# First-window schedule: second-half column scaling moved to GpSimd, with projection pieces and ScalarE copies reordered

A Trainium2 kernel in raw Bass, reviewed for correctness before it was run.

## The reference

~~~python
import math
import jax, jax.numpy as jnp
from jax import lax
import numpy as np
D_MODEL = 1024
BATCH = 1
SEQ = 256
DEPTH = 2
N_MIXERS = 3
N_ATTN_LAYERS = len(range(0, DEPTH, N_MIXERS))
N_CONV_LAYERS = len(range(1, DEPTH, N_MIXERS))
N_SGU_LAYERS = len(range(2, DEPTH, N_MIXERS))
ATTN_HEADS = 8
ATTN_HEAD_DIM = D_MODEL // (2 * ATTN_HEADS)
Q_BLOCK = 128
REL_BUCKETS = 32
REL_MAX_DIST = 128
CONV_WIDTH = 3
SGU_CHUNK = 128
SGU_GROUPS = 8
SGU_GROUP_DIM = D_MODEL // SGU_GROUPS
PEER_HEADS = 8
PEER_NKEYS = 128
PEER_EXPERTS = PEER_NKEYS * PEER_NKEYS
PEER_KEY_DIM = 256
PEER_HALF = PEER_KEY_DIM // 2
PEER_TOPK = 16
PEER_TOKEN_BLOCK = 128
EPS = 1e-6
kernel_name = "hybrid_diffattn_shortconv_gmlp_peer"
F32 = jnp.float32
def rmsnorm(x, g):
    xf = x.astype(F32)
    y = xf * lax.rsqrt(jnp.mean(xf * xf, axis=-1, keepdims=True) + EPS)
    return (y * g.astype(F32)).astype(x.dtype)
def rel_bucket(dist):
    n = jnp.maximum(dist, 0)
    max_exact = REL_BUCKETS // 2
    nf = jnp.maximum(n, 1).astype(F32)
    large = max_exact + (jnp.log(nf / max_exact) / math.log(REL_MAX_DIST / max_exact)
                         * (REL_BUCKETS - max_exact)).astype(jnp.int32)
    large = jnp.minimum(large, REL_BUCKETS - 1)
    return jnp.where(n < max_exact, n, large)
def lambda_init_fn(layer_idx):
    return 0.8 - 0.6 * math.exp(-0.3 * layer_idx)
def diff_attention(h, w_qkv, q_gain, k_gain, lam_q1, lam_k1, lam_q2, lam_k2, sub_gain, w_o,
                   rel_bias, lam_init):
    B, S, D = h.shape
    H, DH = ATTN_HEADS, ATTN_HEAD_DIM
    qkv = h @ w_qkv
    q = rmsnorm(qkv[..., :D].reshape(B, S, H, 2, DH), q_gain)
    k = rmsnorm(qkv[..., D:2 * D].reshape(B, S, H, 2, DH), k_gain)
    v = qkv[..., 2 * D:].reshape(B, S, H, 2 * DH)
    lam = (jnp.exp(jnp.sum(lam_q1.astype(F32) * lam_k1.astype(F32)))
           - jnp.exp(jnp.sum(lam_q2.astype(F32) * lam_k2.astype(F32))) + lam_init)
    scale = DH ** -0.5
    pos = jnp.arange(S, dtype=jnp.int32)
    outs = []
    for blk in range(S // Q_BLOCK):
        start = blk * Q_BLOCK
        end = start + Q_BLOCK
        dist = pos[start:end, None] - pos[None, :end]
        bias = jnp.transpose(rel_bias[rel_bucket(dist)], (2, 0, 1)).astype(F32)
        logits = (jnp.einsum('bqhmd,bkhmd->bhmqk', q[:, start:end], k[:, :end]).astype(F32) * scale
                  + bias[None, :, None])
        logits = jnp.where(dist >= 0, logits, -jnp.inf)
        p = jax.nn.softmax(logits, axis=-1)
        attn = (p[:, :, 0] - lam * p[:, :, 1]).astype(v.dtype)
        outs.append(jnp.einsum('bhqk,bkhe->bqhe', attn, v[:, :end]))
    o = jnp.concatenate(outs, axis=1)
    o = rmsnorm(o, sub_gain) * (1.0 - lam_init)
    return o.reshape(B, S, D) @ w_o
def short_conv(h, w_in, conv_w, w_out):
    D = h.shape[-1]
    bcx = h @ w_in
    b_gate, c_gate, xin = bcx[..., :D], bcx[..., D:2 * D], bcx[..., 2 * D:]
    z = c_gate * xin
    zc = lax.conv_general_dilated(z, conv_w[:, None, :].astype(z.dtype), window_strides=(1,),
                                  padding=[(CONV_WIDTH - 1, 0)],
                                  dimension_numbers=('NWC', 'WIO', 'NWC'),
                                  feature_group_count=D)
    return (b_gate * zc) @ w_out
def spatial_gating_mlp(h, w_in, v_gain, w_s, b_s, w_out):
    B, S, D = h.shape
    z = jax.nn.gelu(h @ w_in)
    u, v = z[..., :D], rmsnorm(z[..., D:], v_gain)
    v = v.reshape(B, S // SGU_CHUNK, SGU_CHUNK, SGU_GROUPS, SGU_GROUP_DIM)
    mask = jnp.tril(jnp.ones((SGU_CHUNK, SGU_CHUNK), dtype=bool))
    w = jnp.where(mask[None], w_s, 0.0).astype(v.dtype)
    sv = (jnp.einsum('gts,bnsgc->bntgc', w, v)
          + jnp.transpose(b_s, (1, 0))[None, None, :, :, None])
    return (u * sv.reshape(B, S, D)) @ w_out
def peer_ffn(h, w_q, sub_keys, u_tab, v_tab):
    B, S, D = h.shape
    T = B * S
    xt = h.reshape(T, D)
    q = (xt @ w_q).reshape(T, PEER_HEADS, 2, PEER_HALF)
    s = jnp.einsum('thpd,hpkd->thpk', q, sub_keys).astype(F32)
    s_top, i_top = lax.top_k(s, PEER_TOPK)
    cand = (s_top[:, :, 0, :, None] + s_top[:, :, 1, None, :]).reshape(T, PEER_HEADS, -1)
    cand_idx = (i_top[:, :, 0, :, None] * PEER_NKEYS + i_top[:, :, 1, None, :]).reshape(T, PEER_HEADS, -1)
    best, pos = lax.top_k(cand, PEER_TOPK)
    idx = jnp.take_along_axis(cand_idx, pos, axis=-1)
    gates = jax.nn.softmax(best, axis=-1)
    def expert_block(args):
        xb, ib, gb = args
        act = jnp.einsum('chkd,cd->chk', u_tab[ib], xb)
        act = (jax.nn.gelu(act.astype(F32)) * gb).astype(xb.dtype)
        return jnp.einsum('chk,chkd->cd', act, v_tab[ib])
    nb = T // PEER_TOKEN_BLOCK
    out = lax.map(expert_block, (xt.reshape(nb, PEER_TOKEN_BLOCK, D),
                                 idx.reshape(nb, PEER_TOKEN_BLOCK, PEER_HEADS, PEER_TOPK),
                                 gates.reshape(nb, PEER_TOKEN_BLOCK, PEER_HEADS, PEER_TOPK)))
    return out.reshape(B, S, D)
def setup_inputs(seed: int = 0) -> dict:
    key = jax.random.key(seed)
    ks = iter(jax.random.split(key, 32))
    D = D_MODEL
    NA, NC, NS = N_ATTN_LAYERS, N_CONV_LAYERS, N_SGU_LAYERS
    DH = ATTN_HEAD_DIM
    def nrm(shape, scale):
        return jax.random.normal(next(ks), shape, F32) * scale
    return {
        "x": nrm((BATCH, SEQ, D), 1.0),
        "rel_bias": nrm((REL_BUCKETS, ATTN_HEADS), 0.5),
        "norm_mix": 1.0 + nrm((DEPTH, D), 0.02),
        "norm_ffn": 1.0 + nrm((DEPTH, D), 0.02),
        "attn_w_qkv": nrm((NA, D, 3 * D), D ** -0.5),
        "attn_q_gain": 1.0 + nrm((NA, DH), 0.02),
        "attn_k_gain": 1.0 + nrm((NA, DH), 0.02),
        "attn_lam_q1": nrm((NA, DH), 0.1),
        "attn_lam_k1": nrm((NA, DH), 0.1),
        "attn_lam_q2": nrm((NA, DH), 0.1),
        "attn_lam_k2": nrm((NA, DH), 0.1),
        "attn_sub_gain": 1.0 + nrm((NA, 2 * DH), 0.02),
        "attn_w_o": nrm((NA, D, D), D ** -0.5),
        "conv_w_in": nrm((NC, D, 3 * D), D ** -0.5),
        "conv_w": nrm((NC, CONV_WIDTH, D), CONV_WIDTH ** -0.5),
        "conv_w_out": nrm((NC, D, D), D ** -0.5),
        "sgu_w_in": nrm((NS, D, 2 * D), D ** -0.5),
        "sgu_v_gain": 1.0 + nrm((NS, D), 0.02),
        "sgu_w_s": nrm((NS, SGU_GROUPS, SGU_CHUNK, SGU_CHUNK), SGU_CHUNK ** -0.5),
        "sgu_b_s": 1.0 + nrm((NS, SGU_GROUPS, SGU_CHUNK), 0.02),
        "sgu_w_out": nrm((NS, D, D), D ** -0.5),
        "peer_w_q": nrm((DEPTH, D, PEER_HEADS * PEER_KEY_DIM), D ** -0.5),
        "peer_keys": nrm((DEPTH, PEER_HEADS, 2, PEER_NKEYS, PEER_HALF), PEER_HALF ** -0.5),
        "peer_u": nrm((DEPTH, PEER_EXPERTS, D), D ** -0.5),
        "peer_v": nrm((DEPTH, PEER_EXPERTS, D), 0.25),
    }
def reference(x, rel_bias, norm_mix, norm_ffn,
              attn_w_qkv, attn_q_gain, attn_k_gain, attn_lam_q1, attn_lam_k1, attn_lam_q2,
              attn_lam_k2, attn_sub_gain, attn_w_o,
              conv_w_in, conv_w, conv_w_out,
              sgu_w_in, sgu_v_gain, sgu_w_s, sgu_b_s, sgu_w_out,
              peer_w_q, peer_keys, peer_u, peer_v):
    h = x
    for i in range(DEPTH):
        m, j = i % N_MIXERS, i // N_MIXERS
        hn = rmsnorm(h, norm_mix[i])
        if m == 0:
            y = diff_attention(hn, attn_w_qkv[j], attn_q_gain[j], attn_k_gain[j],
                               attn_lam_q1[j], attn_lam_k1[j], attn_lam_q2[j], attn_lam_k2[j],
                               attn_sub_gain[j], attn_w_o[j], rel_bias, lambda_init_fn(i))
        elif m == 1:
            y = short_conv(hn, conv_w_in[j], conv_w[j], conv_w_out[j])
        else:
            y = spatial_gating_mlp(hn, sgu_w_in[j], sgu_v_gain[j], sgu_w_s[j], sgu_b_s[j],
                                   sgu_w_out[j])
        h = h + y
        h = h + peer_ffn(rmsnorm(h, norm_ffn[i]), peer_w_q[i], peer_keys[i], peer_u[i], peer_v[i])
    return h
_drawn_inputs = setup_inputs
def setup_inputs(seed=0):
    import zlib
    import numpy as np
    out = dict(_drawn_inputs(seed))
    spreads = {}
    factors = {'attn_lam_q2': 2.799, 'attn_lam_k2': 5.201, 'attn_lam_k1': 2.87}
    for name, (base, spread) in spreads.items():
        noise = np.random.default_rng([zlib.crc32(name.encode()), seed]).standard_normal(out[name].shape)
        drawn = base * np.exp(spread * noise) if base else spread * noise
        out[name] = __import__('jax').numpy.asarray(drawn.astype(out[name].dtype))
    for name, factor in factors.items():
        out[name] = (out[name] * factor).astype(out[name].dtype)
    return out
~~~

## The kernel before

This version passed the check below.

Parts that the change does not touch are left out, as marked.

~~~python
import math
from contextlib import ExitStack
import numpy as np
import concourse.bass as bass
from concourse import mybir
F32 = mybir.dt.float32
U32 = mybir.dt.uint32
ALU = mybir.AluOpType
ACT = mybir.ActivationFunctionType
AX = mybir.AxisListType
P = 128
D = 1024
SEQ = 256
DEPTH = 2
KT = D // P
HEADS = 8
DH = 64
BUCKETS = 32
MAX_DIST = 128
PH = 8
TOPK = 16
NKEYS = 128
EXPERTS = NKEYS * NKEYS
SLOTS = PH * TOPK
RING = 8
SPLIT = 2
WINDOWS = DEPTH * (SEQ // P)
ALL = WINDOWS * SLOTS
CHUNK = 512
EPS = 1e-6
LAM_INIT = 0.8 - 0.6 * math.exp(-0.3 * 0)
LOW = -3.0e38
MASKED = -1.0e30
# ... lines 34 to 41 left out
CONSTS = {}
# ... lines 43 to 45 left out
CONST_COLUMNS = sum(size for _, size in CONSTS.values())
# ... lines 47 to 49 left out
AT = (
# ... lines 51 to 63 left out
SECOND_HEAD = 0
FIRST_NORM = 8
LATE_RANK_PROJECT = {1: 0, 2: 25, 3: 50}
RANK_AT = {(1, 2): 133, (1, 3): 149}
HALF = KT // 2
RANK_PIECES = {(0, 1): 2, (0, 2): 2, (0, 3): 1, (1, 0): 2}
LATE_IN_PROJECT = {2: 9, 1: 17, 5: 33, 3: 41}
SHARED = {(1, "in", 0), (1, "in", 4), (1, "in", 5), (1, "out", 0), (1, "wq", 3),
          (3, "in", 2), (3, "in", 3), (3, "in", 5), (3, "out", 0), (3, "out", 1), (3, "wq", 2), (3, "wq", 3)}
PARTS = 2
DEEP = KT // PARTS
WARM = 3
# ... lines 76 to 103 left out
def build(nc, consts, x_rows, x_cols, bias_rows, ffn_rows, w_qkv, w_o, conv_w_in, conv_w_out, peer_w_q, peer_keys, peer_uv, out):
    with ExitStack() as ctx:
        def sb(name, shape, dt=F32):
            return ctx.enter_context(nc.sbuf_tensor(name, shape, dt))
        def psum(name):
            return ctx.enter_context(nc.psum_tensor(name, [P, 512], F32))
        def sem(name):
            return ctx.enter_context(nc.semaphore(name))
# ... lines 112 to 176 left out
        def pool_of(name, banks=None):
            return Pool(banks or [psum(f"{name}0"), psum(f"{name}1")], [sem(f"{name}_written{i}") for i in range(2)],
                        [sem(f"{name}_read{i}") for i in range(2)])
        pp, tt, ss, ff = pool_of("pp"), pool_of("tt"), pool_of("ss"), pool_of("ff", acc)
        x_in = [sem("x_in0"), sem("x_in1")]
        x_cols_in = [sem("x_cols_in0"), sem("x_cols_in1")]
        x_first_in = sem("x_first_in")
        const_in = sem("const_in")
        bias_in = sem("bias_in")
        gain_in = sem("gain_in")
        keys_in = sem("keys_in")
        w_in = {place: sem(f"w_in{place}") for place in range(2, 11)}
        holes_in = sem("holes_in")
        w_first_in = [sem(f"w_first_in{i}") for i in range(4)]
        w_second_in = sem("w_second_in")
        warm_ready = sem("warm_ready")
        part_in = [sem(f"part_in{i}") for i in range(PARTS)]
        part_used = sem("part_used")
        v_first_used = sem("v_first_used")
        x_scaled = sem("x_scaled")
        mix_scaled = sem("mix_scaled")
        ffn_scaled = sem("ffn_scaled")
        h_ready = sem("h_ready")
        h_finished = sem("h_finished")
        gains_made = sem("gains_made")
        lam_sum = sem("lam_sum")
        lam_exp = sem("lam_exp")
        q_normed = sem("q_normed")
        k_normed = sem("k_normed")
        logit_max = sem("logit_max")
        exps = sem("exps")
        attn_ready = sem("attn_ready")
        y_ready = sem("y_ready")
        yT_ready = sem("yT_ready")
        z_ready = sem("z_ready")
        score_used = sem("score_used")
# ... lines 213 to 230 left out
        STREAM = 0
        places = {STREAM: stream[:, :], 6: spare[:, :], 7: kept[:, 0, :], 8: kept[:, 1, :], 9: kept_work, 10: ring[:, 6:8, :].rearrange("p r d -> p (r d)")}
        HOLES = 11
# ... lines 234 to 239 left out
        loads = [(0, "in", 0, 4), (0, "in", 2, 5), (0, "in", 1, STREAM), (0, "in", 3, 3), (0, "in", 4, 2), (0, "in", 5, 7),
                 (0, "out", 0, 8), (0, "out", 1, STREAM), (0, "wq", 0, 5), (1, "in", 2, HOLES), (1, "in", 1, 9), (0, "wq", 1, STREAM)]
        loads += [(0, "wq", 2, STREAM), (1, "in", 3, STREAM), (0, "wq", 3, 7),
                  (1, "out", 1, STREAM), (1, "wq", 0, STREAM), (1, "wq", 1, STREAM), (1, "wq", 2, STREAM)]
        loads += [(2, "in", 2, 6), (2, "out", 0, 8), (2, "in", 4, STREAM), (2, "in", 3, 7), (2, "out", 1, 9), (2, "in", 5, 10), (2, "in", 0, STREAM),
                  (2, "in", 1, STREAM), (2, "wq", 0, STREAM), (2, "wq", 1, STREAM)]
        loads += [(3, "in", 4, STREAM), (2, "wq", 2, 6), (2, "wq", 3, 7), (3, "in", 0, STREAM), (3, "in", 1, STREAM),
                  (3, "wq", 0, STREAM), (3, "wq", 1, STREAM)]
        held_at = {}
        for place in (*places, HOLES):
            for i, load in enumerate(load for load in loads if load[3] == place):
                held_at[load[:3]] = place, i
        FIRST_ROWS, LATER_ROWS = (2, 3, 6, 7, 4, 5, 0, 1), (2, 3, 4, 5, 0, 1)
# ... lines 253 to 273 left out
        def weights(n, what, c, k):
# ... lines 275 to 277 left out
            return places[place][:, k * CHUNK:(k + 1) * CHUNK]
        def copied(eng, pool, *keys):
            for key in keys:
                eng.wait_ge(pool.read_sem(key), pool.times(key) + 1)
# ... lines 282 to 285 left out
        def _(pe):
# ... lines 287 to 291 left out
            def wait_weights(n, what, c, k):
# ... lines 293 to 304 left out
                elif k == 0:
                    pe.wait_ge(w_in[place], 16 * (before + 1))
            def project_part(pool, n, what, c, src, ks, columns=slice(0, CHUNK), part=""):
                width = columns.stop - columns.start
                key = (n, what + part, c)
# ... lines 310 to 323 left out
            def transpose4(key, tiles):
# ... lines 325 to 327 left out
                t.then_inc(tt.written_sem(key), 1)
            def tiles(src, first, count=4):
                return [src[:, (first + j) * P:(first + j + 1) * P] for j in range(count)]
            def turn_qk(n, what, c):
# ... lines 332 to 346 left out
            def mix_values(n, c):
                copied(pe, tt, *((n, "attn", 2 * c + kb) for kb in range(n + 1)))
                for m in range(n + 1):
                    copied(pe, ff if m and c == 0 else pp, (m, "in", 4 + c))
                bank = take(values_pool(n), (n, "values", c))
                for i in range(4):
# ... lines 353 to 366 left out
            def turn_queries(n, c, part="", js=range(2)):
                copied(pe, pp, (n, "wq" + part, c))
                transpose4((n, "qt" + part, c), tiles(query_rows(n, c), 2 * js[0], 2 * len(js)))
            def score_keys(n, c, part="", js=range(2)):
                pe.wait_ge(keys_in, 16 * (n // 2 + 1))
                copied(pe, tt, (n, "qt" + part, c))
                key = (n, "score" + part, c)
                bank = take(ss, key)
# ... lines 375 to 377 left out
            def front():
                low, high, every = range(4), range(4, KT), range(KT)
                pe.wait_ge(warm_ready, 1)
                for _ in range(WARM):
                    nc.tensor.matmul(acc[0][:, :], diag[:, 0, :], diag[:, 0:4, :].rearrange("p a t -> p (a t)"), start=True, stop=True)
                pe.wait_ge(const_in, 16)
                pe.wait_ge(x_scaled, 1)
                bank = take(pp, (0, "in", 0))
                for k in every:
                    if k < 3:
                        pe.wait_ge(w_first_in[k], 16)
                    if k == 4:
                        pe.wait_ge(x_scaled, 2)
                        pe.wait_ge(w_first_in[3], 16)
                    if k == 6:
                        pe.wait_ge(w_in[4], 16)
                    mm = nc.tensor.matmul(bank[:, :], xT[:, k, :], weights(0, "in", 0, k), start=(k == 0), stop=(k == KT - 1))
                mm.then_inc(pp.written_sem((0, "in", 0)), 1)
                project_part(pp, 0, "in", 2, xT, every)
                project_part(pp, 0, "in", 1, xT, every)
                turn_qk(0, "q", 0)
                turn_qk(0, "k", 0)
                project_part(pp, 0, "in", 3, xT, range(0, 3))
                copied(pe, tt, (0, "q", 0), (0, "k", 0))
                logits(0, 0)
                project_part(pp, 0, "in", 3, xT, range(3, 6))
                logits(0, 1)
                project_part(pp, 0, "in", 3, xT, range(6, KT))
                turn_qk(0, "q", 1)
                project_part(pp, 0, "in", 4, xT, every)
                turn_qk(0, "k", 1)
                project_part(pp, 0, "in", 5, xT, range(0, 2))
                copied(pe, tt, (0, "q", 1), (0, "k", 1))
                logits(0, 2)
                turn_attention(0, 0, 0)
                project_part(pp, 0, "in", 5, xT, range(2, 3))
                logits(0, 3)
                mix_values(0, 0)
                project_part(pp, 0, "in", 5, xT, range(3, KT))
                pe.wait_ge(x_scaled, 3)
                project_part(ff, 1, "in", 0, xT1, range(0, 2))
                turn_y(0, 0)
                project_part(ff, 1, "in", 0, xT1, range(2, 3))
                copied(pe, tt, (0, "y", 0))
                project_part(pp, 0, "out", 0, yT, range(0, 2))
                turn_attention(0, 1, 0)
                project_part(pp, 0, "out", 0, yT, range(2, 3))
                mix_values(0, 1)
                project_part(pp, 0, "out", 0, yT, range(3, 4))
                project_part(pp, 0, "out", 1, yT, low)
                project_part(ff, 1, "in", 0, xT1, range(3, 4))
                turn_y(0, 1)
                project_part(ff, 1, "in", 0, xT1, range(4, 5))
                copied(pe, tt, (0, "y", 1))
                project_part(pp, 0, "out", 0, yT, high)
                project_part(pp, 0, "out", 1, yT, range(4, 6))
                turn_h(0, "f", 0)
                project_part(pp, 0, "out", 1, yT, range(6, KT))
                copied(pe, tt, (0, "f", 0))
                project_part(pp, 0, "wq", 0, xT, low, slice(0, 256), "a")
                turn_h(0, "f", 1)
                project_part(ff, 1, "in", 0, xT1, range(5, 6))
                copied(pe, tt, (0, "f", 1))
                project_part(pp, 0, "wq", 0, xT, high, slice(0, 256), "a")
                project_part(ff, 1, "in", 0, xT1, range(6, 7))
                turn_queries(0, 0, "a", range(0, 1))
                project_part(ff, 1, "in", 0, xT1, range(7, KT))
                score_keys(0, 0, "a", range(0, 1))
                project_part(pp, 0, "wq", 0, xT, every, slice(256, 512), "b")
                project_part(ff, 1, "in", 4, xT1, range(0, 2))
                turn_queries(0, 0, "b", range(1, 2))
                project_part(ff, 1, "in", 4, xT1, range(2, 4))
                score_keys(0, 0, "b", range(1, 2))
                project_part(ff, 1, "in", 4, xT1, range(4, KT))
            def rank(n, c, at):
                if n and c == 0:
                    for half in range(2):
                        yield at + HALF * half
                        copied(pe, tt, (n, "f", half))
                        yield from project(pp, n, "wq", c, xT, at + HALF * half, range(HALF * half, HALF * (half + 1)))
                else:
                    yield from project(pp, n, "wq", c, xT, at)
                yield at + 10
                turn_queries(n, c)
                yield at + 12
                score_keys(n, c)
            def late(c):
                yield from rank(0, c, LATE_RANK_PROJECT[c])
            def late_input(c):
                yield from project(pp, 1, "in", c, xT1, LATE_IN_PROJECT[c])
            def turn_late(what, c):
                yield steady_of(1)[f"{what}{c}"]
                turn_qk(1, what, c)
            def attention(c):
                at = steady_of(1)
                for pair in (2 * c, 2 * c + 1):
                    yield at[f"logits{c}"] + 2 * (pair - 2 * c)
                    if pair == 2 * c:
                        copied(pe, tt, (1, "q", c), (1, "k", c))
                    logits(1, pair)
                for kb in range(2):
# ... lines 479 to 485 left out
            def output(n):
                at = steady_of(n)
                for half in range(2):
                    for c in range(2):
                        yield at[f"out{c}{half}"]
                        if c == 0 and n == 1:
                            copied(pe, tt, (1, "y", half))
                        elif c == 0:
                            pe.wait_ge(yT_ready, 2 * (n - 2) + half + 1)
# ... lines 495 to 500 left out
            def experts(n, c):
                yield from rank(n, c, steady_of(n)[f"wq{c}"])
            def gated_input(n):
                at = steady_of(n)
# ... lines 505 to 552 left out
        def _(sp):
            def matrix_of(n, what, c):
                return {"in": in_dram[n // 2], "out": out_w_dram[n // 2], "wq": peer_w_q[n // 2]}[what][c]
            def last_reader(n, what, c):
                if (n + 1, what, c) in SHARED:
                    n = n + 1
                return n, "wqb" if (n, what, c) == (0, "wq", 0) else what, c
            def load_first():
                place, columns = places[held(0, "in", 0)[0]], matrix_of(0, "in", 0)
                sp.dma_start(xT[:, 0:4, :].rearrange("p k t -> p (k t)"), x_cols[0][:, 0:4 * P]).then_inc(x_first_in, 16)
                for k in range(2):
                    sp.dma_start(place[:, k * CHUNK:(k + 1) * CHUNK], columns[:, k * CHUNK:(k + 1) * CHUNK]).then_inc(w_first_in[k], 16)
                sp.dma_start(xT[:, 4:KT, :].rearrange("p k t -> p (k t)"), x_cols[0][:, 4 * P:]).then_inc(x_cols_in[0], 16)
                sp.dma_start(place[:, 2 * CHUNK:4 * CHUNK], columns[:, 2 * CHUNK:4 * CHUNK]).then_inc(w_first_in[2], 16)
                sp.dma_start(place[:, 4 * CHUNK:6 * CHUNK], columns[:, 4 * CHUNK:6 * CHUNK]).then_inc(w_first_in[3], 16)
# ... lines 568 to 571 left out
            def load_stream(n, what, c, before, previous):
                size = DEEP * CHUNK
                for part in range(PARTS):
                    if previous is not None and part < PARTS - 1:
                        sp.wait_ge(part_used, (PARTS - 1) * (before - 1) + part + 1)
                    elif previous is not None:
# ... lines 578 to 585 left out
            for n, what, c, place in loads:
# ... lines 587 to 590 left out
                elif (n, what, c) not in ((0, "in", 0), (0, "in", 2)):
# ... lines 592 to 597 left out
                        written(sp, values_pool(1), (1, "values", 1))
                    elif place == 10:
                        sp.wait_ge(v_used, max(s for s in range(ALL) if row_of[s] in (6, 7)) + 1)
                    sp.dma_start(places[place], matrix_of(n, what, c)).then_inc(w_in[place], 16)
                if (n, what, c) == (0, "wq", 1):
                    written(sp, pp, (0, "out", 1))
                    load_holes(holes[0:2], matrix_of(1, "in", 2))
                previous[place] = n, what, c
            for b in range(2):
                for c in range(2 - b):
                    sp.wait_ge(h_finished, 2 * (2 + b) + c + 1)
                    sp.dma_start(out_dram[b][:, c * CHUNK:(c + 1) * CHUNK], h[:, b, c * CHUNK:(c + 1) * CHUNK]).then_inc(out_done, 16)
            sp.wait_ge(out_done, 64)
        @block.gpsimd
        def _(pool):
            for n in range(WINDOWS):
                for k in range(SLOTS):
                    s = n * SLOTS + k
                    if s == 0:
                        pool.wait_ge(idx_ready, 1)
                    elif s == TOPK // 2:
                        pool.wait_ge(idx_ready, 2)
                    elif k % TOPK == 0:
                        pool.wait_ge(idx_ready, s // TOPK + 2)
                    if s < RING:
                        if ring_at(s) < 2:
                            written(pool, ff, (1, "in", 4))
                        elif ring_at(s) < 4:
                            written(pool, pp, (0, "in", 3))
                        elif ring_at(s) < 6:
                            written(pool, ff, (1, "in", 0))
                        else:
                            written(pool, pp, (0, "wqb", 0))
                    else:
                        pool.wait_ge(v_used, row_before[s] + 1)
                    dst, landed, _ = slot(s)
                    at = s % (2 * SLOTS)
                    if s < ALL - SPLIT:
                        nc.gpsimd.indirect_dma_start(dst, None, uv_dram, bass.IndirectOffsetOnAxis(idx[:, at:at + 1], 0)).then_inc(landed, 16)
                    else:
                        last = s - ALL + SPLIT
                        nc.gpsimd.indirect_dma_start(dst[:, 0:D], None, half_dram, bass.IndirectOffsetOnAxis(idx_last[:, 0, last:last + 1], 0)).then_inc(landed, 16)
            for s in range(ALL - SPLIT, ALL):
                dst, _, _ = slot(s)
                last = s - ALL + SPLIT
                nc.gpsimd.indirect_dma_start(dst[:, D:], None, half_dram, bass.IndirectOffsetOnAxis(idx_last[:, 1, last:last + 1], 0)).then_inc(v_last_in[s - ALL], 16)
        @block.scalar
        def _(act):
            def copy(pool, key, dst, scale=1.0):
                written(act, pool, key)
                width = 1
                for size in dst.shape[1:]:
                    width *= size
                src = pool.bank(key)[:, 0:width]
                if len(dst.shape) == 3:
                    src = src.rearrange("p (a c) -> p a c", a=dst.shape[1])
                nc.scalar.activation(dst, src, ACT.Copy, scale=scale).then_inc(pool.read_sem(key), 1)
            def copy_scaled(key, dst, columns):
                written(act, tt, key)
                for j in range(4):
                    ins = nc.scalar.activation(dst[:, j, :], tt.bank(key)[:, j * P:(j + 1) * P], ACT.Copy, scale=columns[:, j:j + 1])
                ins.then_inc(tt.read_sem(key), 1)
            def copy_in(pool, n, c):
                if n < 2:
                    dst = mixed_rows(n, c) if c < 4 else vrows[:, n, (c - 4) * CHUNK:(c - 3) * CHUNK]
                else:
                    dst = rows[:, c % 2 * CHUNK:(c % 2 + 1) * CHUNK]
                act.wait_ge(mix_scaled, n + 1)
                copy(pool, (n, "in", c), dst, scale_mix[:, n:n + 1])
            def copy_qk(n, what, c):
                if what == "q":
                    copy(tt, (n, "q", c), qTa[:, 4 * c:4 * c + 4, :], gains[:, 0:1])
                else:
                    copy(tt, (n, "k", c), kTh[:, n, 4 * c:4 * c + 4, :], qk_gain[:, 1:2])
            def exponentials(n, c, first, count):
                nk = (n + 1) * P
                at = c * P if n == 0 else 0
                act.wait_ge(logit_max, 2 * n + c + 1)
                for i in range(first, first + count):
                    nc.scalar.activation(ex[:, i, at:at + nk], ex[:, i, at:at + nk], ACT.Exp, bias=mx[:, c, i:i + 1],
                                         accum_out=sums[:, c, i:i + 1]).then_inc(exps, 1)
            def copy_attention(n, c, kb):
                copy(tt, (n, "attn", 2 * c + kb), aT[:, kb, :, :])
            def copy_values(n, c):
                copy(values_pool(n), (n, "values", c), rows[:, c * CHUNK:(c + 1) * CHUNK])
            def copy_y(n, c):
                copy(tt, (n, "y", c), yT[:, 4 * c:4 * c + 4, :], gains[:, 1:2])
            def copy_f(n, c):
                if n and c == 0:
                    written(act, pp, (n - 1, "wq", 3))
                first = n // 2 * KT + 4 * c
                copy_scaled((n, "f", c), xT[:, 4 * c:4 * c + 4, :], gain_ffn[:, first:first + 4])
            def copy_queries(n, c, part="", js=range(2)):
                act.wait_ge(ffn_scaled, n + 1)
                dst = query_rows(n, c)[:, 256 * js[0]:256 * js[0] + 256 * len(js)]
                copy(pp, (n, "wq" + part, c), dst, scale_ffn[:, n:n + 1])
            def copy_turned(n, c, part="", js=range(2)):
                copy(tt, (n, "qt" + part, c), qT[:, 2 * js[0]:2 * js[0] + 2 * len(js), :])
            def copy_scores(n, c, part="", js=range(2)):
# ... lines 697 to 699 left out
                written(act, ss, key)
                first, last = 2 * js[0], 2 * js[0] + 2 * len(js)
                src = ss.bank(key)[:, first * P:last * P].rearrange("p (a c) -> p a c", c=P)
                nc.scalar.activation(score[:, c % 2, first:last, :], src, ACT.Copy).then_inc(ss.read_sem(key), 1)
            def exponential_gates(n, c, js=range(2)):
                act.wait_ge(best_ready, PH * n + 2 * c + js[-1] + 1)
                nc.scalar.activation(best_e[:, js[0]:js[-1] + 1, :], best_e[:, js[0]:js[-1] + 1, :], ACT.Exp).then_inc(best_exp, len(js))
            def front():
                act.dma_start(const[:, :], consts).then_inc(const_in, 16)
                act.wait_ge(w_first_in[0], 16)
                act.dma_start(h[:, 0, :], x_rows[0]).then_inc(x_in[0], 16)
                act.wait_ge(lam_sum, 2)
                nc.scalar.activation(lam_s[:, :], lam_s[:, :], ACT.Exp).then_inc(lam_exp, 1)
                act.wait_ge(w_in[5], 16)
                act.dma_start(bias[:, :, :], bias_rows).then_inc(bias_in, 16)
                copy_in(pp, 0, 0)
                act.dma_start(xT1.rearrange("p k t -> p (k t)"), x_cols[1]).then_inc(x_cols_in[1], 16)
                act.dma_start(h[:, 1, :], x_rows[1]).then_inc(x_in[1], 16)
                copy_in(pp, 0, 2)
                act.dma_start(xf[:, 0, :], ffn_rows[0:1, :].partition_broadcast(P)).then_inc(gain_in, 16)
                act.dma_start(keysT[:, :, :].rearrange("p a k -> p (a k)"), peer_keys[0]).then_inc(keys_in, 16)
                copy_in(pp, 0, 1)
                act.wait_ge(gains_made, 1)
                copy_qk(0, "q", 0)
                copy_qk(0, "k", 0)
                copy_in(pp, 0, 3)
                copy_qk(0, "q", 1)
                exponentials(0, 0, 0, 8)
                copy_in(pp, 0, 4)
                copy_qk(0, "k", 1)
                copy_attention(0, 0, 0)
                copy_values(0, 0)
                exponentials(0, 1, 0, 8)
                copy_in(pp, 0, 5)
                copy_y(0, 0)
                copy_attention(0, 1, 0)
                copy_values(0, 1)
                copy_y(0, 1)
                written(act, pp, (0, "in", 5))
                copy_f(0, 0)
                copy_f(0, 1)
                copy_queries(0, 0, "a", range(0, 1))
                copy_turned(0, 0, "a", range(0, 1))
                copy_scores(0, 0, "a", range(0, 1))
                copy_in(ff, 1, 0)
                copy_queries(0, 0, "b", range(1, 2))
                copy_turned(0, 0, "b", range(1, 2))
                copy_scores(0, 0, "b", range(1, 2))
                exponential_gates(0, 0, range(0, 1))
                copy_in(ff, 1, 4)
            def rank(n, c, at):
                yield at + 8
# ... lines 752 to 766 left out
            def turn_late(what, c):
                yield steady_of(1)[f"{what}{c}"] + 1
                copy_qk(1, what, c)
            def attention(c):
                at = steady_of(1)
# ... lines 772 to 779 left out
            def turn_mixed(c):
                yield steady_of(1)[f"y{c}"] + 1
                copy_y(1, c)
            def output(n):
                at = steady_of(n)
# ... lines 785 to 845 left out
        def _(dve):
            done = [0]
            def link(ins):
                done[0] += 1
                ins.then_inc(dve_step, 1)
                dve.wait_ge(dve_step, done[0])
            def rsqrt_of_mean(count, dim, y):
# ... lines 853 to 867 left out
            first_junk = ring[:, 2, 0:D]
            def sum_squares(b, squares=qTa[:, :, :].rearrange("p k t -> p (k t)")):
                link(nc.vector.tensor_tensor_reduce(squares, h[:, b, :], h[:, b, :], 1.0, 0.0, ALU.mult, ALU.add, total[:, :]))
            def square_groups(src3, count, dim, sq):
                sq = sq.rearrange("p (c d) -> p c d", d=dim)
                link(nc.vector.tensor_tensor(sq, src3, src3, ALU.mult))
                link(nc.vector.tensor_reduce(stat[:, 0:count], sq, AX.X, ALU.add))
            def scale_for_mixer(n):
                if n < 2:
                    sum_squares(n, first_junk if n else scratch[:, 0:D])
                else:
                    sum_squares(n % 2)
                yield
                rsqrt_of_mean(1, D, scale_mix[:, n:n + 1])
                dve.sem_inc(mix_scaled, 1)
            def scale_columns(dst, b, first, last):
                gain = gain_mix[:, first:last].unsqueeze(2).to_broadcast([P, last - first, P])
                link(nc.vector.tensor_tensor(dst[:, first:last, :], dst[:, first:last, :], gain, ALU.mult))
                dve.sem_inc(x_scaled, 1)
            def prepare_gains():
                link(nc.vector.tensor_scalar(gains[:, 0:1], qk_gain[:, 0:1], DH ** -0.5, None, ALU.mult))
                link(nc.vector.tensor_scalar(gains[:, 1:2], sub_gain, 1.0 - LAM_INIT, None, ALU.mult))
                dve.sem_inc(gains_made, 1)
                for i in range(2):
                    pair = lam4[:, 2 * i, :]
                    link(nc.vector.tensor_tensor(pair, pair, lam4[:, 2 * i + 1, :], ALU.mult))
                    link(nc.vector.tensor_reduce(lam_s[:, i:i + 1], pair, AX.X, ALU.add))
                    dve.sem_inc(lam_sum, 1)
            def prepare_lambda():
                dve.wait_ge(lam_exp, 1)
                link(nc.vector.tensor_tensor(neg_lam[:, :], lam_s[:, 1:2], lam_s[:, 0:1], ALU.subtract))
                link(nc.vector.tensor_scalar(neg_lam[:, :], neg_lam[:, :], -LAM_INIT, None, ALU.add))
            def norm_qk(pool, n, c):
                copied(dve, pool, (n, "in", c))
                src = mixed_rows(n, c).rearrange("p (c d) -> p c d", d=DH)
                if (n, c) == (1, 3):
                    written(dve, tt, (1, "attn", 1))
                square_groups(src, 8, DH, rows[:, 0:CHUNK] if n == 1 and c < 3 else scratch[:, 0:CHUNK])
                yield
                rsqrt_of_mean(8, DH, root[:, 0:8])
                yield
                link(nc.vector.tensor_tensor(src, src, root[:, 0:8].unsqueeze(2).to_broadcast([P, 8, DH]), ALU.mult))
                dve.sem_inc(q_normed if c < 2 else k_normed, 1)
            def add_bias(n, bank_no):
# ... lines 912 to 1042 left out
            def first_head():
# ... lines 1044 to 1049 left out
                shape = [P, half, half]
                link(nc.vector.tensor_tensor(few.rearrange("p (a c) -> p a c", c=half), top[:, 0, 0:half].unsqueeze(2).to_broadcast(shape),
                                             top[:, 1, 0:half].unsqueeze(1).to_broadcast(shape), ALU.add))
                whole(top8([few], [best[:, 0, 0:half]], [pos[:, 0, 0:half]]))
                first_indices(0, half, 3)
                for j in range(2):
                    ins = nc.vector.match_replace(rows2[j], top[:, j, 0:half], rows2[j], LOW)
                link(ins)
                whole(top8(rows2, [top[:, k, half:TOPK] for k in range(2)], [top_i[:, k, half:TOPK] for k in range(2)]))
                link(nc.vector.tensor_copy(top_f[:, 0:2, half:TOPK], top_i[:, 0:2, half:TOPK]))
                shape = [P, TOPK, TOPK]
                link(nc.vector.tensor_tensor(cand[:, 0, :, :], top[:, 0, :].unsqueeze(2).to_broadcast(shape),
                                             top[:, 1, :].unsqueeze(1).to_broadcast(shape), ALU.add))
                flat = cand[:, 0, :, :].rearrange("p a c -> p (a c)")
                link(nc.vector.match_replace(flat, best[:, 0, 0:half], flat, LOW))
                whole(top8([flat], [best[:, 0, half:TOPK]], [pos[:, 0, half:TOPK]]))
                first_indices(half, TOPK, 4)
                link(nc.vector.tensor_tensor(best_e[:, 0, :], best[:, 0, :], best[:, 0, 0:1].to_broadcast([P, TOPK]), ALU.subtract))
                dve.sem_inc(best_ready, 1)
            def first_indices(first, last, bits):
                span = 1 << bits
                count = last - first
                where = pos[:, 0, first:last]
                link(nc.vector.tensor_scalar(pos2[:, 0, 0, 0:count], where, bits, None, ALU.logical_shift_right))
                link(nc.vector.tensor_scalar(pos2[:, 0, 1, 0:count], where, span - 1, None, ALU.bitwise_and))
                link(nc.vector.tensor_copy(pos_f[:, 0, :, 0:count], pos2[:, 0, :, 0:count]))
                shape = [P, 2, count, span]
                hot = pick[:, 32:48, 0:span].rearrange("p (h k) a -> p h k a", h=2)
                link(nc.vector.tensor_tensor(hot, pos_f[:, 0, :, 0:count].unsqueeze(3).to_broadcast(shape),
                                             iota[:, 0:span].unsqueeze(1).unsqueeze(1).to_broadcast(shape), ALU.is_equal))
                link(nc.vector.tensor_tensor(hot, hot, top_f[:, 0:2, 0:span].unsqueeze(2).to_broadcast(shape), ALU.mult))
                link(nc.vector.tensor_reduce(row_f[:, 0, :, 0:count], hot, AX.X, ALU.add))
                link(nc.vector.scalar_tensor_tensor(out=idx_f[:, 0, 0:count], in0=row_f[:, 0, 0, 0:count], scalar=float(NKEYS),
                                                    in1=row_f[:, 0, 1, 0:count], op0=ALU.mult, op1=ALU.add))
                link(nc.vector.tensor_copy(idx[:, first:last], idx_f[:, 0, 0:count]))
                dve.sem_inc(idx_ready, 1)
            def gate_values(n, c, js=range(2)):
# ... lines 1087 to 1091 left out
                link(nc.vector.reciprocal(best_s[:, j0:j1], best_s[:, j0:j1]))
                g3 = gates[:, at:at + size].rearrange("p (h k) -> p h k", k=TOPK)
                link(nc.vector.tensor_tensor(g3, best_e[:, j0:j1, :], best_s[:, j0:j1].unsqueeze(2).to_broadcast([P, j1 - j0, TOPK]), ALU.mult))
            def whole(steps):
                for _ in steps:
                    pass
            def paced(steps, at, per_slot):
                for i, _ in enumerate(steps):
                    if i % per_slot == per_slot - 1:
                        yield at + (i + 1) // per_slot
            def front():
                link(nc.vector.memset(diag[:, 0:4, :], 0.0))
                dve.sem_inc(warm_ready, 1)
                dve.wait_ge(const_in, 16)
                dve.wait_ge(x_first_in, 16)
                scale_columns(xT, 0, 0, 4)
                dve.wait_ge(x_cols_in[0], 16)
                scale_columns(xT, 0, 4, KT)
                prepare_gains()
                dve.wait_ge(x_in[0], 16)
                whole(scale_for_mixer(0))
                whole(norm_qk(pp, 0, 0))
                prepare_lambda()
                whole(norm_qk(pp, 0, 2))
                whole(norm_qk(pp, 0, 1))
                dve.wait_ge(bias_in, 16)
                for bank_no in range(4):
                    add_bias(0, bank_no)
                negative_max(0, 0)
                whole(norm_qk(pp, 0, 3))
                dve.wait_ge(x_cols_in[1], 16)
                scale_columns(xT1, 1, 0, KT)
                whole(difference(0, 0))
                for bank_no in range(4, 8):
                    add_bias(0, bank_no)
                negative_max(0, 1)
                whole(norm_values(0, 0))
                whole(difference(0, 1))
                whole(norm_values(0, 1))
                dve.wait_ge(x_in[1], 16)
                whole(scale_for_mixer(1))
                add_output(0, 0)
                add_output(0, 1)
                whole(scale_for_experts(0))
                expert_rows(0)
                first_head()
                gate_values(0, 0, range(0, 1))
            def first_norm():
                yield FIRST_NORM
                yield from paced(norm_qk(ff, 1, 0), FIRST_NORM, 1)
            def second_head():
                yield SECOND_HEAD
# ... lines 1144 to 1258 left out
def laid_out(inputs):
# ... lines 1260 to 1262 left out
    parts = dict(ident=np.eye(P, dtype=np.float32), iota=np.tile(np.arange(TOPK, dtype=np.float32), (P, 1)),
# ... lines 1264 to 1266 left out
                 lam=np.tile(np.concatenate([inputs[f"attn_lam_{name}"][0] for name in ("q1", "k1", "q2", "k2")]), (P, 1)))
# ... lines 1268 to 1275 left out
def kernel(**inputs):
# ... lines 1277 to 1280 left out
    for name, a in laid_out({name: np.asarray(a) for name, a in inputs.items()}).items():
        a = np.ascontiguousarray(a)
        arrays[f"in_{name}_dram"] = a
        args.append(nc.dram_tensor(f"in_{name}_dram", a.shape, mybir.dt.from_np(a.dtype), kind="ExternalInput").ap())
    out = nc.dram_tensor("out_0_dram", (1, SEQ, D), F32, kind="ExternalOutput").ap()
# ... lines 1286 to 1289 left out
~~~

## The change

The change takes the scaling of the second token half's columns, `xT1`, off the busy vector engine and gives it to GpSimd, which is idle until the first expert indices are known. A new semaphore, `x1_scaled`, hands the result to the tensor engine. In its second half, the first query projection of window 0 now starts on each column as soon as ScalarE has copied it, the first three of them counted by `f_column_copied`. The pieces of the `(1, "in", 0)` and `(1, "in", 4)` projections are spread again over the tensor engine's waits, and two ScalarE copies swap places to match.

~~~diff
--- before.py
+++ after.py
@@ -193,8 +193,10 @@
         part_in = [sem(f"part_in{i}") for i in range(PARTS)]
         part_used = sem("part_used")
         v_first_used = sem("v_first_used")
         x_scaled = sem("x_scaled")
+        x1_scaled = sem("x1_scaled")
+        f_column_copied = sem("f_column_copied")
         mix_scaled = sem("mix_scaled")
         ffn_scaled = sem("ffn_scaled")
         h_ready = sem("h_ready")
         h_finished = sem("h_finished")
@@ -403,53 +405,55 @@
                 project_part(pp, 0, "in", 3, xT, range(3, 6))
                 logits(0, 1)
                 project_part(pp, 0, "in", 3, xT, range(6, KT))
                 turn_qk(0, "q", 1)
-                project_part(pp, 0, "in", 4, xT, every)
+                project_part(pp, 0, "in", 4, xT, range(0, 5))
                 turn_qk(0, "k", 1)
-                project_part(pp, 0, "in", 5, xT, range(0, 2))
+                project_part(pp, 0, "in", 4, xT, range(5, 6))
                 copied(pe, tt, (0, "q", 1), (0, "k", 1))
                 logits(0, 2)
+                project_part(pp, 0, "in", 4, xT, range(6, KT))
                 turn_attention(0, 0, 0)
-                project_part(pp, 0, "in", 5, xT, range(2, 3))
+                project_part(pp, 0, "in", 5, xT, range(0, 1))
                 logits(0, 3)
                 mix_values(0, 0)
-                project_part(pp, 0, "in", 5, xT, range(3, KT))
-                pe.wait_ge(x_scaled, 3)
-                project_part(ff, 1, "in", 0, xT1, range(0, 2))
+                project_part(pp, 0, "in", 5, xT, range(1, KT))
                 turn_y(0, 0)
-                project_part(ff, 1, "in", 0, xT1, range(2, 3))
+                pe.wait_ge(x1_scaled, 1)
+                project_part(ff, 1, "in", 0, xT1, range(0, 1))
                 copied(pe, tt, (0, "y", 0))
                 project_part(pp, 0, "out", 0, yT, range(0, 2))
                 turn_attention(0, 1, 0)
                 project_part(pp, 0, "out", 0, yT, range(2, 3))
                 mix_values(0, 1)
                 project_part(pp, 0, "out", 0, yT, range(3, 4))
                 project_part(pp, 0, "out", 1, yT, low)
-                project_part(ff, 1, "in", 0, xT1, range(3, 4))
                 turn_y(0, 1)
-                project_part(ff, 1, "in", 0, xT1, range(4, 5))
+                project_part(ff, 1, "in", 0, xT1, range(1, 2))
                 copied(pe, tt, (0, "y", 1))
                 project_part(pp, 0, "out", 0, yT, high)
                 project_part(pp, 0, "out", 1, yT, range(4, 6))
                 turn_h(0, "f", 0)
                 project_part(pp, 0, "out", 1, yT, range(6, KT))
                 copied(pe, tt, (0, "f", 0))
                 project_part(pp, 0, "wq", 0, xT, low, slice(0, 256), "a")
                 turn_h(0, "f", 1)
-                project_part(ff, 1, "in", 0, xT1, range(5, 6))
-                copied(pe, tt, (0, "f", 1))
-                project_part(pp, 0, "wq", 0, xT, high, slice(0, 256), "a")
-                project_part(ff, 1, "in", 0, xT1, range(6, 7))
+                for k in high:
+                    if k < KT - 1:
+                        pe.wait_ge(f_column_copied, k)
+                    else:
+                        copied(pe, tt, (0, "f", 1))
+                    project_part(pp, 0, "wq", 0, xT, (k,), slice(0, 256), "a")
+                project_part(ff, 1, "in", 0, xT1, range(2, 3))
                 turn_queries(0, 0, "a", range(0, 1))
-                project_part(ff, 1, "in", 0, xT1, range(7, KT))
+                project_part(ff, 1, "in", 0, xT1, range(3, 4))
                 score_keys(0, 0, "a", range(0, 1))
                 project_part(pp, 0, "wq", 0, xT, every, slice(256, 512), "b")
-                project_part(ff, 1, "in", 4, xT1, range(0, 2))
+                project_part(ff, 1, "in", 0, xT1, range(4, 6))
                 turn_queries(0, 0, "b", range(1, 2))
-                project_part(ff, 1, "in", 4, xT1, range(2, 4))
+                project_part(ff, 1, "in", 0, xT1, range(6, KT))
                 score_keys(0, 0, "b", range(1, 2))
-                project_part(ff, 1, "in", 4, xT1, range(4, KT))
+                project_part(ff, 1, "in", 4, xT1, every)
             def rank(n, c, at):
                 if n and c == 0:
                     for half in range(2):
                         yield at + HALF * half
@@ -609,8 +613,11 @@
                     sp.dma_start(out_dram[b][:, c * CHUNK:(c + 1) * CHUNK], h[:, b, c * CHUNK:(c + 1) * CHUNK]).then_inc(out_done, 16)
             sp.wait_ge(out_done, 64)
         @block.gpsimd
         def _(pool):
+            pool.wait_ge(const_in, 16)
+            pool.wait_ge(x_cols_in[1], 16)
+            nc.gpsimd.tensor_tensor(xT1, xT1, gain_mix[:, 0:KT].unsqueeze(2).to_broadcast([P, KT, P]), ALU.mult).then_inc(x1_scaled, 1)
             for n in range(WINDOWS):
                 for k in range(SLOTS):
                     s = n * SLOTS + k
                     if s == 0:
@@ -655,8 +662,10 @@
             def copy_scaled(key, dst, columns):
                 written(act, tt, key)
                 for j in range(4):
                     ins = nc.scalar.activation(dst[:, j, :], tt.bank(key)[:, j * P:(j + 1) * P], ACT.Copy, scale=columns[:, j:j + 1])
+                    if j < 3 and key[0:2] == (0, "f"):
+                        ins.then_inc(f_column_copied, 1)
                 ins.then_inc(tt.read_sem(key), 1)
             def copy_in(pool, n, c):
                 if n < 2:
                     dst = mixed_rows(n, c) if c < 4 else vrows[:, n, (c - 4) * CHUNK:(c - 3) * CHUNK]
@@ -724,15 +733,15 @@
                 copy_qk(0, "k", 0)
                 copy_in(pp, 0, 3)
                 copy_qk(0, "q", 1)
                 exponentials(0, 0, 0, 8)
+                copy_qk(0, "k", 1)
                 copy_in(pp, 0, 4)
-                copy_qk(0, "k", 1)
                 copy_attention(0, 0, 0)
                 copy_values(0, 0)
                 exponentials(0, 1, 0, 8)
+                copy_y(0, 0)
                 copy_in(pp, 0, 5)
-                copy_y(0, 0)
                 copy_attention(0, 1, 0)
                 copy_values(0, 1)
                 copy_y(0, 1)
                 written(act, pp, (0, "in", 5))
@@ -879,9 +888,9 @@
                     sum_squares(n % 2)
                 yield
                 rsqrt_of_mean(1, D, scale_mix[:, n:n + 1])
                 dve.sem_inc(mix_scaled, 1)
-            def scale_columns(dst, b, first, last):
+            def scale_columns(dst, first, last):
                 gain = gain_mix[:, first:last].unsqueeze(2).to_broadcast([P, last - first, P])
                 link(nc.vector.tensor_tensor(dst[:, first:last, :], dst[:, first:last, :], gain, ALU.mult))
                 dve.sem_inc(x_scaled, 1)
             def prepare_gains():
@@ -1103,11 +1112,11 @@
                 link(nc.vector.memset(diag[:, 0:4, :], 0.0))
                 dve.sem_inc(warm_ready, 1)
                 dve.wait_ge(const_in, 16)
                 dve.wait_ge(x_first_in, 16)
-                scale_columns(xT, 0, 0, 4)
+                scale_columns(xT, 0, 4)
                 dve.wait_ge(x_cols_in[0], 16)
-                scale_columns(xT, 0, 4, KT)
+                scale_columns(xT, 4, KT)
                 prepare_gains()
                 dve.wait_ge(x_in[0], 16)
                 whole(scale_for_mixer(0))
                 whole(norm_qk(pp, 0, 0))
@@ -1118,10 +1127,8 @@
                 for bank_no in range(4):
                     add_bias(0, bank_no)
                 negative_max(0, 0)
                 whole(norm_qk(pp, 0, 3))
-                dve.wait_ge(x_cols_in[1], 16)
-                scale_columns(xT1, 1, 0, KT)
                 whole(difference(0, 0))
                 for bank_no in range(4, 8):
                     add_bias(0, bank_no)
                 negative_max(0, 1)
~~~

## The check

The check is the build for the chip, then a run in the instruction-level simulator with its race detector on. The run must end, and the outputs must be finite and agree with the reference within bounds. The ways it can end:

A. it passes
B. a data race: two accesses to the same memory (SBUF, PSUM or DRAM) that nothing orders, a PSUM bank conflict among them
C. a semaphore race: a wait that different increments can meet, or an increment or clear that is not ordered with a wait and can change what the wait sees
D. deadlock or hang: instructions wait on each other for ever, whether the build finds the cycle, the simulator stops, or the run times out
E. NaN or inf turns up in an output or on the way
F. wrong values: finite, but they differ from the reference by more than the check allows
G. a read of memory that was never written or still holds another tile's data, or an access out of bounds
H. the build refuses the kernel: no space, an operand or instruction that the hardware rules do not allow, or a check of the builder such as low-precision accumulation
I. the chip stops the program with an error

## The review, before the run

**`xT1` scaling.** The writer is now GpSimd, behind `pool.wait_ge(const_in, 16)` and `pool.wait_ge(x_cols_in[1], 16)`. The reader is PE, behind `pe.wait_ge(x1_scaled, 1)`, placed before the first `xT1` piece. There is one increment for one wait. All operands are in SBUF, float32, with shape [128, 8, 128] and a broadcast gain. ScalarE issues the load early in its stream, so Pool cannot starve there. `x_scaled` now reaches 2, and the only visible waits on it ask for 1 and 2. Safe.

**`f_column_copied`.** The condition `j < 3 and key[0:2] == (0, "f")` gives 3 increments for half 0 and 3 for half 1, all from ScalarE in order. PE waits for 4, 5 and 6 at k = 4, 5 and 6, which are the first three columns of half 1. For k = 7 it uses `copied(pe, tt, (0, "f", 1))`. Counts and columns match. Passing `(k,)` for `ks` is safe if the unseen body of `project_part` only iterates or tests membership; this is a small build risk.

**Overwrite of `xT`.** `written(act, pp, (0, "in", 5))` still precedes `copy_f`, and `(0, "in", 4)` finishes before `(0, "in", 5)` on PE. Safe.

**Bank order.** The order of first pieces is unchanged in `pp` (in 4, in 5, out 0, out 1, wqa, wqb), in `tt`, and in `ff` (`(1, "in", 0)` before `(1, "in", 4)`). Bank numbers and counts therefore stay as they were.

**Middle of the front.** PE now holds `(0, "in", 4)` open across the wait for `(0, "k", 1)`. ScalarE correspondingly runs `copy_qk(0, "k", 1)` before `copy_in(pp, 0, 4)`, so there is no cycle. `copy_y(0, 0)` before `copy_in(pp, 0, 5)` needs only `turn_y(0, 0)`, which PE reaches without that copy. The later wait for `(0, "in", 5)` in `mix_values(0, 1)` comes after PE has finished that projection. Safe.

**End of the front: the place that deserves the least trust.** The ScalarE tail is unchanged. In order it runs:

- `copy_scores(0, 0, "a", range(0, 1))`
- `copy_in(ff, 1, 0)`
- `copy_queries(0, 0, "b", range(1, 2))`

`copy_in` goes through `copy`, whose first line is `written(act, pool, key)`. ScalarE therefore stops until the whole `(1, "in", 0)` projection, through k = 7, has signalled.

Before the change, PE issued the last piece, `range(7, KT)`, ahead of `score_keys(0, 0, "a", ...)`. The ScalarE order fitted that. PE now runs, after the "a" scores:

1. the full `"b"` query projection
2. `project_part(ff, 1, "in", 0, xT1, range(4, 6))`
3. `turn_queries(0, 0, "b", range(1, 2))`
4. `project_part(ff, 1, "in", 0, xT1, range(6, KT))`

Step 3 begins with `copied(pe, pp, (n, "wq" + part, c))`, so it waits for the read increment of `(0, "wqb", 0)`. Only `copy_queries(0, 0, "b", ...)` makes that increment.

PE at step 3 therefore waits for a ScalarE instruction queued behind `copy_in(ff, 1, 0)`. That copy waits for k = 6 and 7 of `(1, "in", 0)`, which PE issues only in step 4. The cycle is PE → ScalarE → PE. The Trainium skill's "TensorE: Matmul & The Clock Gate" gives ScalarE a strict FIFO and lets PE pull only weight loads ahead, so neither engine can step over its wait.

No other increment can release either wait, because each counts exact uses of its bank. The rest follows: `exponential_gates`, `gate_values` and `(1, "in", 4)` are never reached, and neither are the stores or `sp.wait_ge(out_done, 64)`. GpSimd would also stop at the ring slots that wait for `(1, "in", 0)` and `(1, "in", 4)`.

Moving `copy_in(ff, 1, 0)` after `copy_queries(0, 0, "b", ...)` on ScalarE, or issuing step 4 before step 3 on PE, would break the cycle.

**Earlier failures.** No unordered access was found before that point. Numerics are the same multiply on another engine.

A 2%, B 2%, C 1%, D 91%, E 0.5%, F 1%, G 0.5%, H 1.5%, I 0.5%.

Forecast: D.

## The result

The version deadlocked.

~~~text
DeadlockException: Deadlock detected!
simulate(): machine quiescent with 9 timeline(s) still parked — deadlock:
  core 0 I-2708: parked on SemWait { wait: SyncWait { sync_type: semaphore, id: 143, ant_name: Some("part_used"), wait_mode: sem_ge_imm, wait_value: Some(3), wait_reg: None }, receive_overhead_ns: 0 }
  core 0 I-2819: parked on SemWait { wait: SyncWait { sync_type: semaphore, id: 113, ant_name: Some("ff_written1"), wait_mode: sem_ge_imm, wait_value: Some(1), wait_reg: None }, receive_overhead_ns: 8 }
  core 0 I-286: parked on SemWait { wait: SyncWait { sync_type: semaphore, id: 103, ant_name: Some("pp_read1"), wait_mode: sem_ge_imm, wait_value: Some(5), wait_reg: None }, receive_overhead_ns: 12 }
  core 0 I-4977: parked on SemWait { wait: SyncWait { sync_type: semaphore, id: 113, ant_name: Some("ff_written1"), wait_mode: sem_ge_imm, wait_value: Some(1), wait_reg: None }, receive_overhead_ns: 8 }
  core 0 I-4979: parked on DeviceAcquire { device: Engine { engine: Activation, component: WAIT_STAGE }, role: OTHER, parts: DeviceParts { mask: 65535, mode: 0 } }
  core 0 I-9276: parked on SemWait { wait: SyncWait { sync_type: semaphore, id: 166, ant_name: Some("best_exp"), wait_mode: sem_ge_imm, wait_value: Some(1), wait_reg: None }, receive_overhead_ns: 7 }
  core 0 I-9278: parked on DeviceAcquire { device: Engine { engine: DVE, component: WAIT_STAGE }, role: OTHER, parts: DeviceParts { mask: 65535, mode: 0 } }
  core 0 I-9280: parked on DeviceAcquire { device: Engine { engine: DVE, component: WAIT_STAGE }, role: OTHER, parts: DeviceParts { mask: 65535, mode: 0 } }
  core 0 I-9282: parked on DeviceAcquire { device: Engine { engine: DVE, component: WAIT_STAGE }, role: OTHER, parts: DeviceParts { mask: 65535, mode: 0 } }
  Core 0: PE waits for ACT, ACT waits for PE.
  Core 0: PE is stuck at I-286 (EventSemaphore, just before kernel.py:329): pp_read1 (Sem103) is 4 and must be >= 5. ACT I-4980 (Activation, kernel.py:661) would add 1, but comes 2 instructions after I-4977, where ACT is stuck; 18 more instructions would add to it.
  Core 0: ACT is stuck at I-4977 (Activation, kernel.py:661): ff_written1 (Sem113) is 0 and must be >= 1. PE I-290 (Matmult, kernel.py:317) would add 1, but comes 4 instructions after I-286, where PE is stuck; 1 more instruction would add to it.
  Core 0: PL is stuck at I-2819 (RegisterMove, just before kernel.py:643): ff_written1 (Sem113) is 0 and must be >= 1. PE I-290 (Matmult, kernel.py:317) would add 1, but comes 4 instructions after I-286, where PE is stuck; 1 more instruction would add to it.
[cut]
~~~

## The repair

A later version passed the same check. Against the failing version:

~~~diff
--- before.py
+++ after.py
@@ -744,21 +744,21 @@
                 copy_attention(0, 1, 0)
                 copy_values(0, 1)
                 copy_y(0, 1)
                 written(act, pp, (0, "in", 5))
                 copy_f(0, 0)
                 copy_f(0, 1)
                 copy_queries(0, 0, "a", range(0, 1))
                 copy_turned(0, 0, "a", range(0, 1))
                 copy_scores(0, 0, "a", range(0, 1))
-                copy_in(ff, 1, 0)
                 copy_queries(0, 0, "b", range(1, 2))
                 copy_turned(0, 0, "b", range(1, 2))
+                copy_in(ff, 1, 0)
                 copy_scores(0, 0, "b", range(1, 2))
                 exponential_gates(0, 0, range(0, 1))
                 copy_in(ff, 1, 4)
             def rank(n, c, at):
                 yield at + 8
                 copy_queries(n, c)
                 yield at + 10
                 copy_turned(n, c)
                 yield at + 12
~~~

## Why

**The fault.** PE and ScalarE run their shared work in orders that cannot both be followed. The lines are the end of PE's `front()`, which the change reordered, and the end of ScalarE's `front()`, which it left alone there.

PE, in code order after `score_keys(0, 0, "a", range(0, 1))`:

1. `project_part(pp, 0, "wq", 0, xT, every, slice(256, 512), "b")`
2. `project_part(ff, 1, "in", 0, xT1, range(4, 6))`
3. `turn_queries(0, 0, "b", range(1, 2))`, which opens with `copied(pe, pp, (n, "wq" + part, c))`
4. `project_part(ff, 1, "in", 0, xT1, range(6, KT))`

ScalarE, in code order after `copy_scores(0, 0, "a", range(0, 1))`:

1. `copy_in(ff, 1, 0)`
2. `copy_queries(0, 0, "b", range(1, 2))`

PE waits in step 3 for the read of `(0, "wqb", 0)`. ScalarE's step 2 gives it, behind step 1. ScalarE waits in step 1 for `(1, "in", 0)`. PE's step 4 gives it, behind step 3. Neither wait can be met.

**The message.** PE is stuck with `pp_read1 (Sem103) is 4 and must be >= 5`. The `pp` keys in PE's order are in 0, in 2, in 1, in 3, in 4, in 5, out 0, out 1, wqa, wqb. If they alternate over two banks, bank 1 holds in 2, in 3, in 5, out 1 and wqb, so the missing fifth read is that of wqb. `take` is left out, but the number fits.

After the wait at I-286, `turn_queries` with `range(1, 2)` issues two transposes, and step 4 issues k = 6 and k = 7. That makes four instructions, and the message places I-290, the matmul that would raise `ff_written1`, four after I-286. So I-290 is k = 7 of `(1, "in", 0)`.

ScalarE is stuck at I-4977, whose printed line 661 is the activation in `copy`, with `ff_written1` at 0. I-4980, from the same line, would raise `pp_read1` and comes two instructions later.

In the version before, `project_part(ff, 1, "in", 0, xT1, range(7, KT))` stood ahead of the "a" scores. PE had thus finished that projection before ScalarE's `copy_in(ff, 1, 0)` could hold anything up.

**The other parked engines.** GpSimd waits for the same `ff_written1`. The vector engine waits for `best_exp`, which `exponential_gates` raises later on ScalarE. The wait on `part_used` belongs to the weight stream in SP's code; the lines that raise it are left out, most likely in PE's projections. By reading, these are consequences of the cycle.

**The repair.** It moves one line: `copy_in(ff, 1, 0)` now follows `copy_turned(0, 0, "b", range(1, 2))`. ScalarE first copies the "b" queries, which meets PE's wait. PE transposes them and issues k = 6 and 7. ScalarE copies the transposes, and then the wait in `copy_in` can be met, since nothing PE needs before k = 7 stands behind it. `copy_scores` for "b" still follows, matching PE's `score_keys` after step 4. The cycle is gone, so this cures the fault and does not hide it.

Nothing else differs between the two versions. The GpSimd scaling with `x1_scaled`, the `f_column_copied` waits and the earlier swaps of `copy_qk` and `copy_y` are all present in the passing run and have nothing to do with it.

**Not settled.** Placing `copy_in` directly after `copy_queries` for "b", or issuing step 4 before step 3 on PE, should also break the cycle by reading. Both are not run.

## On a chip

A chip would hang too: the two waits depend on each other whatever the timing. The Trainium skill's "TensorE: Matmul & The Clock Gate" has ScalarE as a strict FIFO and matmuls in program order, and its "Debugging Trainium Hangs" lists an unsatisfiable set of semaphore waits as a cause of hangs. No chip run is shown.

## The review in hindsight

The review was right in both cause and letter. The deciding step was to write PE's new tail as four numbered steps and set them beside ScalarE's unchanged tail, then to ask which single instruction raises the semaphore PE waits for: "Only `copy_queries(0, 0, "b", ...)` makes that increment." The comparison with the old place of `range(7, KT)` explained why the same ScalarE order had worked before.

The stuck pair in the message is the predicted one: PE before the "b" transposes, ScalarE in the copy of `(1, "in", 0)`. The repair is close to the first of the two remedies, placed one copy later.

One consequence was put a little too strongly. The review says `gate_values` is "never reached", but the vector engine is parked on `best_exp`, most likely inside that function, whose opening lines are left out. It could not finish. This does not touch the verdict.

## What to carry to other kernels

When pieces of a projection are moved later on one engine, find the piece that carries the completion increment and check everything it now stands behind. Then list the consuming engine's copies in order: a copy that waits for that piece must not stand ahead of a copy the producer needs before issuing it. Where neither engine can step over its wait, check both orders together, also in the stretch of the consumer that the diff does not show as edited.
